# Transformer encoder layer: global and banded attention, then gated feed-forward

A Trainium2 kernel in Tile, and a series of changes to it. Each change is traced through the code, then its result is given.

`run` traces Python generators and lets `mix` interleave them: each turn it advances the stream whose share of its weight is smallest, until every stream is exhausted. `proj` and `evac` project row tiles, `heads` builds the transposed queries and keys, `bmax` and `battn` compute the banded heads, and `attn` computes the global heads from `K1`, `K2` and `V`. Those three buffers hold 16 key tiles in four quarters, and `load_kv(q)` fills one quarter from the DRAM buffers `K1D`, `K2D` and `VD`. TensorE does the matmuls, ScalarE and VectorE split values into high and low parts, and GpSimd adds and masks. Semaphores generated from the traced order of reads and writes order the engines and the DMAs, and a runtime flag selects `general`, which repeats the global attention with a score maximum.

## The inputs

The reference program's inputs, by name, type and shape:

~~~text
x: float32 [1, 2048, 1024]
norm_mix_pre: float32 [1, 1024]
w_in: float32 [1, 1024, 1536]
q_norm_a: float32 [1, 64]
k_norm_a: float32 [1, 64]
sink_b: float32 [1, 8]
group_norm_a: float32 [1, 512]
group_norm_b: float32 [1, 512]
w_out: float32 [1, 1024, 1024]
norm_mix_post: float32 [1, 1024]
norm_ffn_pre: float32 [1, 1024]
w_gate: float32 [1, 1024, 2816]
w_up: float32 [1, 1024, 2816]
w_down: float32 [1, 2816, 1024]
norm_ffn_post: float32 [1, 1024]
~~~

## The kernel

This version passes the check below. Parts that the changes do not touch are left out, as marked.

~~~python
from contextlib import ExitStack
import numpy as np
import concourse.bass as bass
import concourse.tile as tile
from concourse import mybir
from concourse.masks import make_identity
from concourse._compat import with_exitstack
F32 = mybir.dt.float32
F32R = mybir.dt.float32r
AF = mybir.ActivationFunctionType
ALU = mybir.AluOpType
AX = mybir.AxisListType
PSUM = bass.MemoryType.PSUM
DRAM = bass.MemoryType.DRAM
P = 128
S = 2048
D = 1024
NT = S // P
NK = D // P
HD = 64
DFF = 2816
NFF = DFF // P
CH = 512
NCH = S // CH
TPC = CH // P
EPS = 1e-6
SAFE_SCORE = 40.0
AHEAD = 3
LATE = 2
HP = 0
GAP = 400
LAG = AHEAD + LATE + 7
POOL_KT = tuple(k for k in range(NT) if k not in (7, 14, 15))
DVE_HI = ()
PREP_NS = 500
P1W = 18000
MX_NS = 200
TAILW = 18000
EARLY = 11
EARLY_NS = 3000
KV_NS = 3500
ES_ROW = 96
B0 = 432
BLAG = 2
PB = 2
GU_ORDER = (1, 6, 2, 7, 5, 4, 3)
FX_P = (1, 6)
W_BUFS = 5
WD_BUFS = 18
TAIL = 3
XR = 3
def f32(ap):
    return ap.bitcast(F32)
def r32(ap):
    return ap.bitcast(F32R)
ROWS = (slice(0, HD), slice(HD, P))
def mix(*streams):
    live = [[0.0, total, gen] for total, gen in streams]
    while live:
        s = min(live, key=lambda e: e[0] / e[1])
        try:
            s[0] += next(s[2])
        except StopIteration:
            live.remove(s)
def chain(*gens):
    for g in gens:
        yield from g
class Layer:
    def __init__(self, ctx, tc, ins, out):
# ... lines 70 to 73 left out
        dram = ctx.enter_context(tc.tile_pool(name="dram", bufs=1, space=DRAM))
        def scratch(name, shape, n):
            return [dram.tile(shape, F32, name=f"{name}{i}") for i in range(n)]
# ... lines 77 to 87 left out
        cp = ctx.enter_context(tc.tile_pool(name="const", bufs=1))
        self.sm = ctx.enter_context(tc.tile_pool(name="small", bufs=3))
        self.ident = cp.tile([P, P], F32, name="ident")
        make_identity(nc, self.ident)
        self.z1 = cp.tile([P, P], F32R, name="z1")
        nc.vector.memset(f32(self.z1)[:, 0:HD], 0.0)
        nc.vector.memset(f32(self.z1)[:, HD:P], 1.0)
        self.ones2 = cp.tile([P, 2], F32, name="ones2")
        nc.vector.memset(self.ones2, 1.0)
        self.mhalf = cp.tile([P, 16], F32, name="mhalf")
        nc.vector.memset(self.mhalf, -0.5)
        self.sink_b = cp.tile([P, 8], F32, name="sink_b")
        self.sink_c = cp.tile([8, 1], F32, name="sink_c")
        self.flag = cp.tile([1, 1], mybir.dt.int32, name="flag")
        self.gg = cp.tile([P, 8], F32, name="gg")
        self.gpre = cp.tile([P, NK], F32, name="gpre")
        self.gf = cp.tile([P, NK], F32, name="gf")
    def pool(self, name, bufs=1, side="left", psum=False):
        kw = {"space": PSUM} if psum else {}
        c = ExitStack()
        p = c.enter_context(self.tc.tile_pool(name=name, bufs=bufs, side=side, reuse_waits="tile", **kw))
        return p, c.close
    def load(self, dst, src, eng=None):
        (eng or self.nc.sync).dma_start(out=dst, in_=src)
    def bcast_row(self, dst, src):
        self.load(dst, src.partition_broadcast(P))
    def rsqrt(self, out, ssq, n, w):
        nc = self.nc
        ms = self.sm.tile([P, 16], F32, tag="ms", name="ms")
        nc.vector.tensor_scalar(ms[:, :w], ssq, 1.0 / n, EPS, op0=ALU.mult, op1=ALU.add)
        nc.gpsimd.tensor_tensor(out, ms[:, :w], self.mhalf[:, :w], op=ALU.pow)
    def bank(self, pool, tag, bufs=1):
        return pool.tile([P, 512], F32, tag=tag, bufs=bufs, name=tag)
    def mm_bank(self):
        return self.bank(self.ps, "mm", 3)
    def run(self):
        nc, tc = self.nc, self.tc
# ... lines 125 to 138 left out
        for g in (self.prep(0), self.prep(1)):
            for _ in g:
                pass
        mix((2 * 15552, self.proj((0, 1))), (24000, self.wait(20000, self.prep(2))))
        for t in range(2, NT):
            b = []
# ... lines 145 to 147 left out
            else:
                if t >= 3 and not last:
                    b += [self.battn(t - 3), self.bfin(t - 3)]
                b += [self.heads(t - 1)]
            b += [self.prep(t + 1)] if t + 1 < NT else []
            if not last:
                b += [self.bmax(t - 2)]
            mix((15552, self.proj((t,))), (P1W, chain(*b)))
        close_wq()
        close_pp()
        close_kv = self.open_kv(False)
        self.load_kv(0)
        b = chain(self.battn(NT - 4), self.bfin(NT - 4), self.bmax(NT - 3), self.battn(NT - 3),
                  self.heads(NT - 1), self.bfin(NT - 3))
        mix((24000, b), (24000, self.wait(EARLY_NS, self.take(EARLY))))
        self.load_kv(NT // 4 - 1)
        close_wp()
        self.ap, close_a = self.pool("ap", 2, side="right")
        tail = chain(self.bmax(NT - 2), self.battn(NT - 2), self.bfin(NT - 2),
                     self.bmax(NT - 1), self.battn(NT - 1), self.bfin(NT - 1))
        mix((TAILW, tail), (36000, self.take(32 + LAG)))
        close_b()
        self.rest(close_a, close_kv, close_ps)
        reg = nc.values_load(self.flag[0:1, 0:1], min_val=0, max_val=1)
        with tc.If(reg > 0):
            self.general()
    def general(self):
        self.ps, close_ps = self.pool("ps", psum=True)
        close_kv = self.open_kv(True)
        for q in range(NT // 4):
            self.load_kv(q)
        self.ap, close_a = self.pool("ap", 2, side="right")
        self.shifts()
        for _ in self.take(32 + LAG):
            pass
        self.rest(close_a, close_kv, close_ps)
    def rest(self, close_a, close_kv, close_ps):
# ... lines 185 to 188 left out
        for t in range(1, NT):
            side = [self.outproj(t - 1)]
            if t in early:
                side.append(self.ffn_prep(early[t], lambda: self.op.tile([P, D], F32, tag="xr", bufs=XR, name="xr"),
                                          lambda: self.bank(self.ps_a, "ow")))
            mix((33000, self.take(32 * t + 32 + LAG)), (11300 + 9 * GAP + 8 * PREP_NS * (len(side) - 1), chain(*side)))
        for _ in self.take(1 << 30):
            pass
        close_a()
# ... lines 198 to 211 left out
        NJ = NFF // 2
        for c in range(2):
            X = {}
            def sweep(c=c, X=X):
                for j in range(NJ):
                    yield from self.gate_up(c, j, X, j == 0)
            if c == 0:
                prep = chain(*(self.ffn_prep(t, self.st, self.gu_bank) for t in range(8, NT)))
                mix((NJ * 56 * 648, sweep()), (8 * 9 * PREP_NS, self.wait(3000, prep)))
            else:
                for _ in sweep():
# ... lines 223 to 226 left out
        self.gfp = self.fd.tile([P, D], F32, tag="gfp", bufs=1, name="gfp")
# ... lines 228 to 231 left out
        close_g()
    def wait(self, ns, gen):
        yield ns
        yield from gen
    def small_consts(self):
        nc = self.nc
        gains = self.sm.tile([1, 2, HD], F32, tag="gains", bufs=1, name="gains")
        big = self.sm.tile([1, 4], F32, tag="big", bufs=1, name="big")
# ... lines 240 to 253 left out
    def b_consts(self):
        nc, bp = self.nc, self.bp
        self.G = self.wp.tile([P, 2, 2, HD], F32, tag="G", bufs=1, name="G")
# ... lines 257 to 261 left out
        self.band = bp.tile([P, 3 * P], F32, tag="band", bufs=1, name="band")
# ... lines 263 to 267 left out
        self.VB = [bp.tile([P, 2, 2, P], F32R, tag=f"VB{r}", bufs=1, name=f"VB{r}") for r in range(self.NR)]
        self.K2B = [bp.tile([HD + 1, 2, P], F32R, tag=f"K2B{r}", bufs=1, name=f"K2B{r}") for r in range(self.NR)]
# ... lines 270 to 273 left out
        self.va = [self.wp.tile([P, 2, 192], F32R, tag=f"va{r}", bufs=1, name=f"va{r}") for r in range(1)]
        self.K2A = [self.wp.tile([HD + 1, 2, P], F32R, tag=f"K2A{r}", bufs=1, name=f"K2A{r}") for r in range(1)]
# ... lines 276 to 279 left out
    def load_w_in(self, k0, k1):
        nc, wp = self.nc, self.wp
        w_in = self.i["w_in"].rearrange("(k p) n -> p k n", p=P)
        if k0 == 0:
            self.w_hi = self.wq.tile([P, NK, 1536], F32R, tag="w_hi", bufs=1, name="w_hi")
            self.w_lo = self.wq.tile([P, NK, 1536], F32R, tag="w_lo", bufs=1, name="w_lo")
        for k in range(k0, k1):
            for n in range(3):
                raw = self.bp.tile([P, 512], F32, tag=("pf", "ph", "pl")[n], bufs=(2, PB, PB)[n], name="wraw")
# ... lines 289 to 302 left out
    def load_x(self, t):
        if t < NT and t not in self.xts:
            if t == 1:
                x_t = self.wp.tile([P, 2, 640], F32, tag="nat", bufs=1, name="x_t")
                x_t = x_t.rearrange("p a b -> p (a b)")[:, 0:D]
            else:
                x_t = self.wp.tile([P, D], F32, tag="x", bufs=1, name="x_t")
            self.load(x_t, self.i["x"][t * P:(t + 1) * P, :])
            self.xts[t] = x_t
    def prep(self, t):
# ... lines 313 to 315 left out
        tab = wp.tile([P, 4, HD], F32, tag="tab", name="tab")
        self.load(tab, self.i["rope"][t * P:(t + 1) * P])
        hl = []
        for h in range(2):
# ... lines 320 to 323 left out
            xh = wp.tile([P, 4, P], F32R, tag="xh", bufs=4, name="xh")
            xl = wp.tile([P, 4, P], F32R, tag="xl", bufs=4, name="xl")
# ... lines 326 to 330 left out
        ssq = sm.tile([P, 1], F32, tag="ssq", name="ssq")
        nc.scalar.activation(x_t, x_t, AF.Square, accum_out=ssq)
        rstd = sm.tile([P, 2], F32, tag="rstd", name="rstd")
        self.rsqrt(rstd[:, 0:1], ssq, D, 1)
        nc.vector.tensor_scalar(rstd[:, 1:2], rstd[:, 0:1], 0.125, None, op0=ALU.mult)
        TA = wp.tile([P, 2, 2, HD], F32, tag="TA", bufs=2, name="TA")
# ... lines 337 to 339 left out
    def proj(self, tiles):
# ... lines 341 to 344 left out
        for k in range(NK):
            for j, (wn, first, last) in enumerate(((0, True, False), (1, False, False), (0, False, True))):
                w = (self.w_hi, self.w_lo)[wn]
                for t in tiles:
                    lhs = self.pre[t][0][k // 4][j // 2][:, k % 4, :]
                    for n in range(3):
                        nc.tensor.matmul(pq[t][n], lhsT=lhs, rhs=w[:, k, n * 512:(n + 1) * 512],
                                         start=(k == 0 and first), stop=(k == NK - 1 and last))
                    yield 648
        for j, t in enumerate(tiles):
# ... lines 355 to 357 left out
    def evac(self, t, pq):
        nc = self.nc
        rstd = self.pre[t][1]
        nat = self.wp.tile([P, 2, 640], F32, tag="nat", bufs=1, name="nat")
        kv = pq[2].rearrange("p (a b) -> p a b", a=2)
        nc.scalar.activation(nat[:, 0, 0:512], pq[0], AF.Copy, scale=rstd[:, 0:1])
        nc.scalar.activation(nat[:, :, 512:640], kv[:, :, 0:P], AF.Copy, scale=rstd[:, 0:1])
        nc.scalar.activation(nat[:, 1, 0:512], pq[1], AF.Copy, scale=rstd[:, 1:2])
        va = self.va[0]
        vb = self.VB[t % self.NR]
        for j, hi, lo in ((0, va[:, :, HD:P], va[:, :, 0:HD]), (1, vb[:, :, 0, 0:HD], vb[:, :, 1, 0:HD])):
            src = kv[:, j, P:2 * P].rearrange("p (g d) -> p g d", g=2)
            nc.scalar.activation(hi, src, AF.Copy, scale=rstd[:, 0:1])
            nc.vector.scalar_tensor_tensor(lo, src, rstd[:, 0:1], f32(hi), op0=ALU.mult, op1=ALU.subtract)
        self.load(self.VD[t // 4][t % 4], f32(va))
        self.nat[t] = nat
    def late_rope(self, t):
        self.rope(t)
        return
        yield
    def rope(self, t):
# ... lines 379 to 383 left out
        sq = wp.tile([P, 640], F32, tag="rs", bufs=1, name="sq")
        nc.scalar.activation(sq, a, AF.Square)
        ss = sm.tile([P, 10], F32, tag="ss", name="ss")
        nc.vector.tensor_reduce(ss, sq.rearrange("p (h d) -> p h d", d=HD), axis=AX.X, op=ALU.add)
        f = sm.tile([P, 10], F32, tag="f", name="f")
        self.rsqrt(f, ss, HD, 10)
        res = []
        for grp in (1, 0):
# ... lines 392 to 394 left out
            rc = wp.tile([P, 640], F32, tag=f"rc{grp}", bufs=1, name="rc")
            rs = wp.tile([P, 640], F32, tag="rs", bufs=1, name="rs")
# ... lines 397 to 402 left out
            for hs, C, Sn in parts:
# ... lines 404 to 407 left out
                nc.vector.tensor_tensor(rs3[:, hs, 32:64], src[:, hs, 0:32],
                                        Sn[:, 32:64].unsqueeze(1).broadcast_to([P, n, 32]), op=ALU.mult)
            nc.vector.tensor_tensor(rc, rc, rs, op=ALU.add)
            res.append(rc3)
        self.roped = res[::-1]
    def heads(self, t):
        nc, wp, bp = self.nc, self.wp, self.bp
        ra, rb = self.roped
        RA = wp.tile([P, 2, 512], F32R, tag="RA", bufs=1, name="RA")
        RB = bp.tile([P, 2, 512], F32R, tag="RB", bufs=3, name="RB")
        tk = self.mm_bank()[:, 0:2 * P].rearrange("p (a c) -> p a c", a=2)
        for j, src in ((1, rb), (0, ra)):
            nc.tensor.transpose(out=tk[:, j, :], in_=src[:, 8:10, :].rearrange("p h d -> p (h d)"),
                                identity=self.ident)
        K1A = wp.tile([P, 2, P], F32R, tag="K1A", bufs=1, name="K1A")
        K2A = self.K2A[0]
        k2b = self.K2B[t % self.NR]
        dst = []
        for s in ((t - 4) // 4, t // 4, (t + 4) // 4):
            pos = t - (4 * s - 1)
            if 0 <= s < NT // 4 and 0 <= pos < 6:
                if s not in self.K1B:
                    self.K1B[s] = bp.tile([P, 2, 6 * P], F32R, tag="K1B", bufs=2, name="K1B")
                dst.append(self.K1B[s][:, :, pos * P:(pos + 1) * P])
        for g in range(2):
            for h in range(2):
                for d in dst:
                    nc.scalar.activation(d[ROWS[h], g, :], tk[ROWS[g], 1, :], AF.Copy)
                nc.scalar.activation(K1A[ROWS[h], g, :], tk[ROWS[g], 0, :], AF.Copy)
            nc.vector.tensor_tensor(k2b[0:HD, g, :], tk[ROWS[g], 1, :], f32(dst[0])[ROWS[g], g, :], op=ALU.subtract)
            nc.vector.tensor_tensor(K2A[0:HD, g, :], tk[ROWS[g], 0, :], f32(K1A)[ROWS[g], g, :], op=ALU.subtract)
        self.load(self.K1D[t // 4][t % 4], f32(K1A))
        self.load(self.K2D[t // 4][t % 4], f32(K2A))
        yield 218
        for src, R in ((rb, RB), (ra, RA)):
            tp = self.mm_bank()
            for p in range(4):
                nc.tensor.transpose(out=tp[:, p * P:(p + 1) * P],
                                    in_=src[:, 2 * p:2 * p + 2, :].rearrange("p h d -> p (h d)"), identity=self.ident)
            for g in range(2):
                nc.scalar.activation(R[ROWS[g], g, :], tp[ROWS[g]], AF.Copy)
                nc.vector.tensor_tensor(R[ROWS[1 - g], g, :], tp[ROWS[g]], f32(R)[ROWS[g], g, :], op=ALU.subtract)
            yield 436
        self.load(self.QA[t], f32(RA))
        self.RB[t] = RB
    def kwin(self, t, kb):
        pos = kb - (4 * (t // 4) - 1)
        return self.K1B[t // 4][:, :, pos * P:(pos + 1) * P]
    def bmax(self, t):
        nc, bp, sm = self.nc, self.bp, self.sm
        RB = self.RB[t]
        R2 = bp.tile([ES_ROW + 2, 2, 512], F32R, tag="R2B", bufs=1, name="R2B")
        for g in range(2):
            self.load(f32(R2)[0:HD, g, :], f32(RB)[ROWS[g], g, :])
        self.R2B[t] = R2
        lo = 1 if t == 0 else 0
        hi = 2 if t == NT - 1 else 3
        n = (hi - lo) * P
        s0 = (t % 4 + lo) * P
        seg = self.K1B[t // 4]
        mx = sm.tile([P, 8], F32, tag="mx", name="mx")
        for h in range(8):
            g, p = h // 4, h % 4
            sc = self.mm_bank()
            nc.tensor.matmul(sc[:, 0:n], lhsT=RB[:, g, p * P:(p + 1) * P], rhs=seg[:, g, s0:s0 + n],
                             start=True, stop=True)
            nc.vector.tensor_tensor_reduce(out=sc[:, 0:n], in0=sc[:, 0:n], in1=self.band[:, lo * P:hi * P],
                                           op0=ALU.add, op1=ALU.max, scale=1.0, scalar=-3.0e38,
                                           accum_out=mx[:, h:h + 1])
            yield 163
        nc.vector.tensor_tensor(mx, mx, self.sink_b, op=ALU.max)
        yield MX_NS
        tp = self.mm_bank()
        nc.tensor.transpose(out=tp[0:8, 0:P], in_=mx, identity=self.ident)
        mr = bp.tile([8, P], F32R, tag="mr", bufs=1, name="mr")
        nc.scalar.activation(mr, tp[0:8, 0:P], AF.Copy, scale=-1.0)
        es = bp.tile([8, P], F32, tag="es", bufs=1, name="es")
        nc.scalar.activation(es, f32(mr), AF.Exp, bias=self.sink_c)
        eh = bp.tile([8, 2, P], F32R, tag="eh", bufs=1, name="eh")
        nc.scalar.activation(eh[:, 0, :], es, AF.Copy)
        nc.vector.tensor_tensor(eh[:, 1, :], es, f32(eh)[:, 0, :], op=ALU.subtract)
        self.load(f32(R2)[HD:HD + 1].rearrange("o g (p c) -> o (g p) c", p=4), f32(mr))
        for j in range(2):
            self.load(f32(R2)[ES_ROW + j:ES_ROW + j + 1].rearrange("o g (p c) -> o (g p) c", p=4), f32(eh)[:, j, :])
        yield 109
    def battn(self, t):
        nc, bp = self.nc, self.bp
        RB, R2 = self.RB.pop(t), self.R2B.pop(t)
        kbs = [kb for kb in (t - 1, t, t + 1) if 0 <= kb < NT]
        units = [(g, kb) for g in range(2) for kb in kbs]
        oT = bp.tile([P, 512], F32, tag="oT", bufs=1, name="oT")
        den = bp.tile([P, 512], F32, tag="den", bufs=1, name="den")
        pend, O = {}, {}
        for u in range(len(units) + BLAG):
            if u < len(units):
                g, kb = units[u]
                sc = self.mm_bank()
                nc.tensor.matmul(sc, lhsT=self.kwin(t, kb)[:, g, :], rhs=RB[:, g, :], start=True, stop=False)
                nc.tensor.matmul(sc, lhsT=self.K2B[kb % self.NR][:, g, :], rhs=R2[0:HD + 1, g, :], start=False, stop=True)
                pf = bp.tile([P, 512], F32, tag="pf", bufs=2, name="pf")
                nc.scalar.activation(pf, sc, AF.Exp)
                if kb != t:
                    sg = 1 if kb > t else -1
                    pv = pf.rearrange("p (h c) -> p h c", h=4)
                    nc.gpsimd.affine_select(out=pv, in_=pv, pattern=[[0, 4], [sg, P]], compare_op=ALU.is_ge,
                                            fill=0.0, base=0, channel_multiplier=-sg)
                ph = bp.tile([P, 512], F32R, tag="ph", bufs=PB, name="ph")
                pl = bp.tile([P, 512], F32R, tag="pl", bufs=PB, name="pl")
                nc.scalar.activation(ph, pf, AF.Copy)
                nc.vector.tensor_tensor(pl, pf, f32(ph), op=ALU.subtract)
                pend[u] = ph, pl
                yield 432 if u >= BLAG else B0
            if u >= BLAG:
                g, kb = units[u - BLAG]
                ph, pl = pend.pop(u - BLAG)
                f, l = kb == kbs[0], kb == kbs[-1]
                if f:
                    O[g] = self.bank(self.ps, "oo", 2)
                V = self.VB[kb % self.NR]
                nc.tensor.matmul(O[g], lhsT=V[:, g, 0, :], rhs=ph, start=f, stop=False)
                nc.tensor.matmul(O[g], lhsT=V[:, g, 1, :], rhs=ph, start=False, stop=False)
                nc.tensor.matmul(O[g], lhsT=V[:, g, 0, :], rhs=pl, start=False, stop=False)
                if l:
                    nc.tensor.matmul(O[g], lhsT=self.z1[ES_ROW:ES_ROW + 2, :], rhs=R2[ES_ROW:ES_ROW + 2, g, :],
                                     start=False, stop=True)
                    nc.scalar.activation(den[ROWS[g]], O[g][HD:P], AF.Copy)
                    nc.scalar.activation(oT[ROWS[g]], O[g][0:HD], AF.Copy)
                yield 648
        self.bend = oT, den
    def bfin(self, t):
        oT, den = self.bend
        for j in range(4):
            self.normalize(oT, den, j)
            yield 200
        self.load(self.OB[t], oT)
    def open_kv(self, general):
        self.shifted = general
        self.ps_a, self.close_pa = self.pool("ps_a", psum=True, side="right")
        self.stream = self.attn()
        self.unit = 0
        self.kv, close_kv = self.pool("kv", 2, side="right")
        ap = self.kv
        self.K1 = ap.tile([P, NT, 2, P], F32R, tag="K1", bufs=1, name="K1")
        self.K2 = ap.tile([HD + 1, NT, 2, P], F32R, tag="K2", bufs=1, name="K2")
        self.V = ap.tile([P, NT, 2, 192], F32R, tag="V", bufs=1, name="V")
        self.qt, self.fin = {}, {}
        self.nxy, self.ns = 0, 0
        self.kv_done = set()
        self.load_q(0)
        return close_kv
    def load_kv(self, q):
        if q in self.kv_done:
            return
        self.kv_done.add(q)
        ts = slice(4 * q, 4 * q + 4)
        self.load(f32(self.K1)[:, ts], self.K1D[q].rearrange("t p g c -> p t g c"))
        self.load(f32(self.K2)[:, ts], self.K2D[q].rearrange("t p g c -> p t g c"))
        self.load(f32(self.V)[:, ts], self.VD[q].rearrange("t p g c -> p t g c"))
    def shifts(self):
        nc, ap, sm = self.nc, self.ap, self.sm
        for t in range(NT):
            RA = [self.kv.tile([P, 512], F32R, tag="pha", bufs=6, name="RAs") for g in range(2)]
            for g in range(2):
                self.load(f32(RA[g]), self.QA[t][:, g, :])
            mx = sm.tile([P, 8, 4], F32, tag="mx4", name="mx4")
            for h in range(8):
                g, p = h // 4, h % 4
                for q in range(4):
                    sc = self.mm_bank()
                    nc.tensor.matmul(sc.rearrange("p (t c) -> p t c", t=4), lhsT=RA[g][:, p * P:(p + 1) * P],
                                     rhs=self.K1[:, 4 * q:4 * q + 4, g, :], start=True, stop=True)
                    nc.vector.tensor_reduce(mx[:, h, q:q + 1], sc, axis=AX.X, op=ALU.max)
            m1 = sm.tile([P, 8], F32, tag="mx", name="m1")
            nc.vector.tensor_reduce(m1, mx, axis=AX.X, op=ALU.max)
            tp = self.mm_bank()
            nc.tensor.transpose(out=tp[0:8, 0:P], in_=m1, identity=self.ident)
            mr = sm.tile([8, P], F32R, tag="mrs", bufs=1, name="mrs")
            nc.scalar.activation(mr, tp[0:8, 0:P], AF.Copy, scale=-1.0)
            self.load(self.SH[t], f32(mr))
        self.load_shift(0)
    def load_q(self, t):
        if t >= NT or t in self.qt:
            return
        R1 = self.kv.tile([P, 2, 512], F32R, tag="R1", name="R1")
        R2 = self.kv.tile([HD + 1, 2, 512], F32R, tag="R2", name="R2")
        self.load(f32(R1), self.QA[t])
        for g in range(2):
            self.load(f32(R2)[0:HD, g, :], self.QA[t][ROWS[g], g, :])
        self.qt[t] = R1, R2
        if t > 0 and self.shifted:
            self.load_shift(t)
    def load_shift(self, t):
        self.load(f32(self.qt[t][1])[HD:HD + 1].rearrange("o g (p c) -> o (g p) c", p=4),
                  self.SH[t].rearrange("(o h) c -> o h c", o=1))
    def s_bank(self, t):
        self.ns += 1
        if t == 0:
            return self.bank(self.ps_a, "ow") if self.ns % 2 == 0 else self.mm_bank()
        return self.bank(self.ps_a, "a1") if self.ns % 4 == 0 else self.mm_bank()
    def xy_banks(self, t):
        if t == 0:
            return [self.bank(self.ps_a, "a1"), self.bank(self.ps_a, "a2")]
        r = []
        for _ in range(2):
            r.append(self.bank(self.ps_a, "a2") if self.nxy % 3 == 2 else self.bank(self.ps, "oo", 2))
            self.nxy += 1
        return r
    def take(self, stop):
        while self.unit < stop:
            try:
                with self.tc.high_priority(offset=HP):
                    c = next(self.stream)
            except StopIteration:
                return
            yield c
    def normalize(self, o, den, j):
        cs = slice(j * P, (j + 1) * P)
        self.nc.vector.reciprocal(den[:, cs], den[:, cs])
        self.nc.vector.tensor_tensor(o[:, cs], o[:, cs], den[:, cs], op=ALU.mult)
    def attn(self):
        nc = self.nc
        units = [(t, g, kt) for t in range(NT) for g in range(2) for kt in range(NT)]
        pend, acc, XY, out, later, norm = {}, {}, {}, {}, {}, {}
        for u in range(len(units) + AHEAD + LATE + 6):
            self.unit = u
            if u < len(units):
                t, g, kt = units[u]
                if g == 0 and kt == 8:
                    self.qt.pop(t - 1, None)
                    self.load_q(t + 1)
                if t == g == 0 and kt % 4 == 0 and kt < 8:
                    self.load_kv(kt // 4)
                    self.load_kv(kt // 4 + 1)
                R1, R2 = self.qt[t]
                sc = self.s_bank(t)
                nc.tensor.matmul(sc, lhsT=self.K1[:, kt, g, :], rhs=R1[:, g, :], start=True, stop=False)
                n = HD + 1 if self.shifted else HD
                nc.tensor.matmul(sc, lhsT=self.K2[0:n, kt, g, :], rhs=R2[0:n, g, :], start=False, stop=True)
                nc.scalar.activation(sc, sc, AF.Exp)
                ph = self.kv.tile([P, 512], F32R, tag="pha", bufs=6, name="pha")
                pl = self.kv.tile([P, 512], F32R, tag="pla", bufs=4, name="pla")
                if kt in DVE_HI:
                    nc.vector.tensor_copy(ph, sc)
                else:
                    nc.scalar.activation(ph, sc, AF.Copy)
                nc.vector.tensor_tensor(pl, sc, f32(ph), op=ALU.subtract)
                if kt in POOL_KT:
# ... lines 655 to 657 left out
                    elif a.dtype == F32R:
                        acc[t, g] = self.kv.tile([P, 512], F32, tag="acc", name="acc")
                        nc.gpsimd.tensor_tensor(acc[t, g], f32(a), f32(ph), op=ALU.add)
                    else:
                        nc.gpsimd.tensor_tensor(a, a, f32(ph), op=ALU.add)
                pend[u] = ph, pl
                yield 432
            if 0 <= u - AHEAD < len(units):
                t, g, kt = units[u - AHEAD]
                ph, pl = pend.pop(u - AHEAD)
                f, l = kt == 0, kt == NT - 1
                if f:
                    XY[t, g] = self.xy_banks(t)
                X, Y = XY[t, g]
                nc.tensor.matmul(X, lhsT=self.V[:, kt, g, 0:P], rhs=ph, start=f, stop=l)
                nc.tensor.matmul(Y, lhsT=self.V[:, kt, g, HD:192], rhs=pl, start=f, stop=False)
                if kt not in POOL_KT:
                    nc.tensor.matmul(Y, lhsT=self.z1, rhs=ph, start=False, stop=False)
                if l:
                    if g == 0:
                        out[t] = (self.ap.tile([P, 512], F32, tag="oa", bufs=2, name="oa"),
                                  self.ap.tile([P, 512], F32, tag="dena", bufs=1, name="dena"))
                    oa = out[t][0]
                    nc.scalar.activation(oa[ROWS[g]], X[HD:P], AF.Copy)
                    nc.vector.tensor_tensor(oa[ROWS[g]], X[0:HD], oa[ROWS[g]], op=ALU.add)
                    later[u + LATE] = t, g
                yield 432
            if u in later:
                t, g = later.pop(u)
                oa, den = out[t]
                X, Y = XY.pop((t, g))
                a = acc.pop((t, g))
                ah = self.ap.tile([P, 512], F32R, tag="aha", bufs=1, name="aha")
                al = self.ap.tile([P, 512], F32R, tag="ala", bufs=1, name="ala")
# ... lines 692 to 695 left out
                nc.scalar.activation(den[ROWS[g]], Y[HD:P], AF.Copy)
                nc.vector.tensor_tensor(oa[ROWS[g]], Y[0:HD], oa[ROWS[g]], op=ALU.add)
                if g == 1:
                    norm[u + 1] = t, oa, den, 0
# ... lines 700 to 707 left out
    def load_w_out(self):
        nc, op = self.nc, self.op
        self.wo_hi = op.tile([P, 8, D], F32R, tag="wo_hi", bufs=1, name="wo_hi")
        self.wo_lo = op.tile([P, 8, D], F32R, tag="wo_lo", bufs=1, name="wo_lo")
        for j in range(8):
            raw = op.tile([P, D], F32, tag="xr", bufs=XR, name="woraw")
            for h in range(2):
                r0 = 512 * (j // 4) + 256 * h + HD * (j % 4)
                self.load(raw[ROWS[h]], self.i["w_out"][r0:r0 + HD])
            nc.scalar.activation(self.wo_hi[:, j], raw, AF.Copy, scale=self.gg[:, j:j + 1])
            nc.vector.scalar_tensor_tensor(self.wo_lo[:, j], raw, self.gg[:, j:j + 1], f32(self.wo_hi[:, j]),
                                           op0=ALU.mult, op1=ALU.subtract)
    def outproj(self, t):
        nc, op, sm = self.nc, self.op, self.sm
        ob = op.tile([P, 512], F32, tag="ob", bufs=1, name="ob")
# ... lines 723 to 725 left out
        for j, o in ((1, ob), (0, self.fin.pop(t))):
            h_ = op.tile([P, 512], F32R, tag="oh", name="oh")
            l_ = op.tile([P, 512], F32R, tag="ol", name="ol")
# ... lines 729 to 732 left out
            sq = op.tile([P, 512], F32, tag="sqo", bufs=1, name="sqo")
            nc.scalar.activation(sq, o, AF.Square)
            yield GAP
            rd = op.tile([P, P], F32, tag="rd", bufs=1, name="rd")
            nc.vector.tensor_reduce(rd, sq.rearrange("p (h c) -> p c h", h=4), axis=AX.X, op=ALU.add)
            nc.tensor.matmul(gs[:, 2 * j:2 * j + 2], lhsT=rd, rhs=self.ones2, start=True, stop=True)
            hl.append((h_, l_))
            yield 430
        hl = hl[::-1]
        rg = sm.tile([P, 4], F32, tag="rg", name="rg")
        self.rsqrt(rg, gs[:, 0:4], 512, 4)
        mix_ = op.tile([P, D], F32, tag="mix", bufs=1, name="mix")
        for n in range(2):
            cs = slice(n * 512, (n + 1) * 512)
            for j in range(2):
# ... lines 748 to 760 left out
                else:
                    nc.vector.scalar_tensor_tensor(mix_[:, cs], ps, rg[:, 2:3], mix_[:, cs],
                                                   op0=ALU.mult, op1=ALU.add)
                yield GAP
        self.load(self.MX[t], mix_)
    def ffn_consts(self, pool):
        self.gpost = pool.tile([P, D], F32, tag="gpost", bufs=1, name="gpost")
        self.bcast_row(self.gpost, self.i["norm_mix_post"])
    def ffn_prep(self, t, tile, bank):
# ... lines 770 to 776 left out
        s2 = sm.tile([P, 2], F32, tag="s2", name="s2")
        r2 = sm.tile([P, 2], F32, tag="r2", name="r2")
# ... lines 779 to 782 left out
        yield PREP_NS
        nc.vector.tensor_tensor(x_t, x_t, m_t, op=ALU.add)
        self.load(self.X2[t], x_t)
        yield PREP_NS
# ... lines 787 to 800 left out
        if not late:
            self.load(self.XA[c][q], xv)
            return
        self.load(self.XB[c][q][:, 0], xv[:, 1])
        xo = tile()
        ov = xo.rearrange("p (s k c) -> p s k c", s=2, k=4)
        self.load(ov, self.XA[c][q])
        T = nc.gpsimd.tensor_tensor
# ... lines 809 to 816 left out
    X_SRC = {1: (0, 0), 2: (0, 1), 3: (1, 0), 7: (1, 1), 6: (1, 2), 5: (1, 3), 4: (1, 4)}
    def x_combo(self, c, p):
        nc = self.nc
        pool = self.fx if p in FX_P else self.fl
        xh = pool.tile([P, 4, CH], F32R, tag=f"xh{p}", bufs=1, name=f"xh{p}")
        xl = pool.tile([P, 4, CH], F32R, tag=f"xl{p}", bufs=1, name=f"xl{p}")
        b, s = self.X_SRC[p]
        for h in range(2):
# ... lines 825 to 830 left out
            for q in range(2):
                nc.scalar.activation(hi[:, q], st[:, q], AF.Copy)
                nc.vector.tensor_tensor(lo[:, q], st[:, q], f32(hi[:, q]), op=ALU.subtract)
        return xh, xl
    def st(self):
        return self.fl.tile([P, D], F32, tag="st", bufs=4, name="st")
    def w_load(self, w, j):
        nc, fx = self.nc, self.fx
        raw = fx.tile([P, NK, 2 * P], F32, tag="wraw", bufs=2, name="wraw")
        self.load(raw, w[:, :, 2 * P * j:2 * P * (j + 1)])
        A = {(r, s): raw[:, 4 * s:4 * s + 4, r * P:(r + 1) * P] for r in (0, 1) for s in (0, 1)}
        S = {i: fx.tile([P, 4, P], F32, tag=f"s{i}", bufs=1, name=f"s{i}") for i in range(1, 5)}
        self.sums(nc.gpsimd, S, A[0, 0], A[0, 1], A[1, 0], A[1, 1])
        return {1: A[0, 0], 2: A[0, 1], 3: S[4], 4: A[1, 1], 5: S[1], 6: S[2], 7: S[3]}
    def sums(self, eng, S, a11, a12, a21, a22):
        eng.tensor_tensor(S[1], a21, a22, op=ALU.add)
        eng.tensor_tensor(S[2], S[1], a11, op=ALU.subtract)
        eng.tensor_tensor(S[3], a11, a21, op=ALU.subtract)
        eng.tensor_tensor(S[4], a12, S[2], op=ALU.subtract)
    def gate_up(self, c, j, X, fresh):
        nc, fx = self.nc, self.fx
        gate = {}
        for u, w in enumerate((self.wg, self.wu)):
            ops = self.w_load(w, j)
            o = {}
            def sb(name, bufs):
                return fx.tile([P, CH], F32, tag=f"{name}{u}", bufs=bufs, name=name)
            def done(key, src):
                if u == 0:
                    nc.scalar.activation(o[key], src, AF.Silu)
                    gate[key] = o[key]
                else:
                    eng = nc.vector if key in ("11", "12") else nc.gpsimd
                    eng.tensor_tensor(gate[key], gate[key], src, op=ALU.mult)
            for p in GU_ORDER:
                if fresh and u == 0:
                    X[p] = self.x_combo(c, p)
                xh, xl = X[p]
                wh = fx.tile([P, 4, P], F32R, tag="wh", bufs=W_BUFS, name="wh")
                wl = fx.tile([P, 4, P], F32R, tag="wl", bufs=W_BUFS, name="wl")
# ... lines 871 to 881 left out
                elif p == 6:
                    o["12"] = sb("c12", 2 - u)
                    nc.vector.tensor_tensor(o["12"], ps, o["11"], op=ALU.add)
                elif p == 7:
                    o["21"] = sb("c21", 2 - u)
                    nc.vector.tensor_tensor(o["21"], ps, o["12"], op=ALU.add)
                elif p == 5:
                    o["22"] = sb("c22", 2 - u)
                    nc.vector.tensor_tensor(o["22"], ps, o["21"], op=ALU.add)
                    nc.vector.tensor_tensor(o["12"], ps, o["12"], op=ALU.add)
                    done("22", o["22"])
                elif p == 4:
                    nc.vector.tensor_tensor(o["21"], o["21"], ps, op=ALU.subtract)
                    done("21", o["21"])
                elif p == 3:
                    nc.vector.tensor_tensor(o["12"], ps, o["12"], op=ALU.add)
                    done("12", o["12"])
                elif p == 2:
                    nc.vector.tensor_tensor(o["11"], ps, o["11"], op=ALU.add)
                    done("11", o["11"])
        S = dict(zip((1, 2, 3, 4), (o["11"], o["12"], o["21"], o["22"])))
# ... lines 903 to 905 left out
    def gu_bank(self):
        self.ngu += 1
        return self.bank(self.ps_g, "gu", 5) if self.ngu % 8 < 5 else self.bank(self.ps_h, "gv", 3)
    NJ = NFF // 2
    B_SRC = {1: (0, 0), 2: (1, 0), 3: (1, 1)}
    def wd_quarter(self, j, r, n):
        st = self.fd.tile([P, CH], F32, tag="wdr", bufs=4, name="wdr")
        f = 2 * j + r
        self.load(st, self.i["w_down"][f * P:(f + 1) * P, n * CH:(n + 1) * CH])
        return st
    def wd_combo(self, p, j):
        nc, fd = self.nc, self.fd
        if p in self.B_SRC:
            src = self.wd_quarter(j, *self.B_SRC[p])
        elif p == 5:
            src = self.T[j] = fd.tile([P, CH], F32, tag=f"T{j}", bufs=1, name=f"T{j}")
# ... lines 922 to 931 left out
        wh = fd.tile([P, CH], F32R, tag="wdh", bufs=WD_BUFS, name="wdh")
        wl = fd.tile([P, CH], F32R, tag="wdl", bufs=WD_BUFS, name="wdl")
        nc.scalar.activation(wh, src, AF.Copy)
        nc.vector.tensor_tensor(wl, src, f32(wh), op=ALU.subtract)
        return wh, wl
    def a_combo(self, p, c, j):
        nc, fd = self.nc, self.fd
        st = fd.tile([P, CH], F32, tag="ar", bufs=3, name="ar")
        self.load(st, self.AC[c][j][:, p - 1])
        ah = fd.tile([P, CH], F32R, tag="ah", bufs=4, name="ah")
        al = fd.tile([P, CH], F32R, tag="al", bufs=4, name="al")
        nc.scalar.activation(ah, st, AF.Copy)
        nc.vector.tensor_tensor(al, st, f32(ah), op=ALU.subtract)
        return ah, al
    def down_product(self, p, c, W, last=False):
        nc = self.nc
# ... lines 948 to 950 left out
        for j1 in ends:
# ... lines 952 to 962 left out
            j0 = j1
        return acc
    def down(self):
        nc, fd = self.nc, self.fd
        self.T, W = {}, {}
        C = [[fd.tile([P, 4, CH], F32, tag=f"C{c}{i}", bufs=1, name=f"C{c}{i}") for i in range(4)] for c in range(2)]
        V = nc.vector.tensor_tensor
        for p in (1, 5, 6, 7, 4):
            for c in range(2):
                acc = self.down_product(p, c, W)
                p1, p5, u2, u4 = C[c]
                for i in range(4):
# ... lines 975 to 979 left out
                    elif p == 6:
                        V(u2[:, i], a, p1[:, i], op=ALU.add)
                        V(u4[:, i], u2[:, i], p5[:, i], op=ALU.add)
                    elif p == 7:
                        V(u2[:, i], a, u2[:, i], op=ALU.add)
                        V(p5[:, i], u2[:, i], p5[:, i], op=ALU.add)
                    else:
                        V(u2[:, i], u2[:, i], a, op=ALU.subtract)
            W = {}
        for c in range(2):
            p1, c22, c21, u4 = C[c]
            acc = self.down_product(3, c, W)
            for i in range(4):
                V(u4[:, i], acc[i], u4[:, i], op=ALU.add)
            for i in range(4):
                self.finish(8 * c + 4 + i, c21[:, i], c22[:, i])
        W = {}
        for c in range(2):
            p1, c22, c21, u4 = C[c]
            acc = self.down_product(2, c, W, last=(c == 1))
            for i in range(4):
                V(p1[:, i], acc[i], p1[:, i], op=ALU.add)
                self.finish(8 * c + i, p1[:, i], u4[:, i])
    def finish(self, t, y0, y1):
        nc, fd, sm = self.nc, self.fd, self.sm
        x_t = fd.tile([P, D], F32, tag="x2", bufs=2, name="x2f")
        self.load(x_t, self.X2[t])
        sq = sm.tile([P, 2], F32, tag="fsq", name="fsq")
        s1 = sm.tile([P, 1], F32, tag="fs1", name="fs1")
        r = sm.tile([P, 1], F32, tag="fr", name="fr")
        for n, y in enumerate((y0, y1)):
            junk = fd.tile([P, CH], F32, tag="junk", bufs=1, name="junkf")
            nc.scalar.activation(junk, y, AF.Square, accum_out=sq[:, n:n + 1])
        nc.vector.tensor_tensor(s1, sq[:, 0:1], sq[:, 1:2], op=ALU.add)
        self.rsqrt(r, s1, D, 1)
        for n, y in enumerate((y0, y1)):
            cs = slice(n * CH, (n + 1) * CH)
            nc.vector.scalar_tensor_tensor(y, y, r, self.gfp[:, cs], op0=ALU.mult, op1=ALU.mult)
            nc.gpsimd.tensor_tensor(x_t[:, cs], x_t[:, cs], y, op=ALU.add)
        self.load(self.out[t * P:(t + 1) * P, :], x_t)
@with_exitstack
def encoder_layer(ctx: ExitStack, tc: tile.TileContext, ins, out):
    Layer(ctx, tc, ins, out).run()
_INS = ["x", "norm_mix_pre", "w_in", "q_norm_a", "k_norm_a", "sink_b", "group_norm_a", "group_norm_b", "w_out",
        "norm_mix_post", "norm_ffn_pre", "w_gate", "w_up", "w_down", "norm_ffn_post"]
def rope_tables():
    rows = S // 64
    row = np.repeat(np.arange(rows, dtype=np.float32), 64)
    col = np.tile(np.arange(64, dtype=np.float32), rows)
# ... lines 1029 to 1033 left out
    for j, ang in ((0, ang_a), (2, ang_b)):
        c, s = np.cos(ang.astype(np.float64)), np.sin(ang.astype(np.float64))
        t[:, j] = np.concatenate([c, c], axis=-1)
        t[:, j + 1] = np.concatenate([-s, s], axis=-1)
    return t
def kernel(**inputs):
    import concourse.bacc as _bacc
# ... lines 1041 to 1047 left out
    for name in _INS + ["rope"]:
        a = arrays[f"in_{name}_dram"]
        args[name] = nc.dram_tensor(f"in_{name}_dram", a.shape, mybir.dt.from_np(a.dtype), kind="ExternalInput").ap()
    out = nc.dram_tensor("out_0_dram", (S, D), F32, kind="ExternalOutput").ap()
    with tile.TileContext(nc) as tc:
        encoder_layer(tc, args, out)
    r = _run(nc, [arrays], core_ids=[0])
    return r.results[0]["out_0_dram"].reshape(1, S, D)
~~~

## The check

Each version is built for the chip and then run in the instruction-level simulator with its race detector on. The run must end, and the outputs must be finite and agree with the reference within bounds. A version can fail by a data race (a PSUM bank conflict among them), a semaphore race, a deadlock, NaN or inf, wrong values, a read of memory that it has not written, or a refusal by the build. The simulator fills memory that was never written with NaN and refuses most reads of bytes that still belong to an earlier tile. Tile gives a tile its slot at its first write; tiles of one tag take their slots in the order in which the code first writes them, while other ready work may be reordered; a deadlock over slots is found when the kernel is built.

## Change 1, to the kernel above

~~~diff
--- before.py
+++ after.py
@@ -556,9 +556,6 @@
         self.load_q(0)
         return close_kv
     def load_kv(self, q):
-        if q in self.kv_done:
-            return
-        self.kv_done.add(q)
         ts = slice(4 * q, 4 * q + 4)
         self.load(f32(self.K1)[:, ts], self.K1D[q].rearrange("t p g c -> p t g c"))
         self.load(f32(self.K2)[:, ts], self.K2D[q].rearrange("t p g c -> p t g c"))
~~~

The change removes the `kv_done` test from `load_kv`, so that each call issues its three loads into `K1`, `K2` and `V`, whether or not the quarter was loaded earlier. Two things are to be checked: whether every repeated load is ordered against the `attn` matmuls that read the same quarter, and whether `K1D`, `K2D` and `VD` hold that quarter's final rows at each call.

`attn` calls `load_kv` only at `t == g == 0`: for quarters 0 and 1 at `kt` 0, and for 1 and 2 at `kt` 4. Each call stands above that step's score matmuls, so in the first pass quarters 0 and 1 are loaded twice before `kt` 0 and `kt` 4 first read them. In `general`, `shifts` reads `K1` between the loads there and the repeats in `attn`. `K1`, `K2` and `V` are single tiles, so a repeat takes no slot. It is tracked as a write behind recorded accesses and ahead of later matmuls, with semaphore waits. The Trainium skill's page "DMA: Bandwidth & Descriptors" names the completion semaphore as what orders dependent DMAs.

`heads(t)` stores `K1D[t // 4][t % 4]` and its `K2D` row; `evac(t)` stores the `VD` row. Quarters 0 to 2 need tiles 0 to 11, and the loop reaches `heads(14)` before `open_kv(False)`. Quarter 3 is loaded after `mix` has drained `heads(NT - 1)`. Nothing rewrites these rows afterwards, so a repeat brings identical values.

Verdict: it passes the check.

Result: the version passed the check.

## Change 2, to the kernel above

~~~diff
--- before.py
+++ after.py
@@ -36,7 +36,7 @@
 P1W = 18000
 MX_NS = 200
 TAILW = 18000
-EARLY = 11
+EARLY = 12
 EARLY_NS = 3000
 KV_NS = 3500
 ES_ROW = 96
~~~

The change raises `EARLY` from 11 to 12, so that `take(EARLY)` advances the `attn` stream further beside the last banded tiles. Two things are to be checked: whether every `kt` whose scores `take(EARLY)` emits lies in a quarter of `K1` and `K2` that `load_kv` has already written, and whether no step taken there reaches `self.ap` before that pool is opened.

`attn` sets `self.unit = u` at the top of a step and first yields after that step's score matmuls. `take(stop)` calls `next` while `self.unit < stop`, so, unless the stream ends, it returns only once the scores of unit `stop` have been emitted. With `EARLY = 12` that unit is `t` 0, `g` 0, `kt` 12. The loads traced by then are quarter 0 in `run` and quarters 1 and 2 in `attn`, which cover `kt` 0 to 11.

`kt` 12 is the first tile of quarter 3. Its load, `self.load_kv(NT // 4 - 1)`, stands after the `mix` that drains `take(EARLY)`. The matmul with `lhsT=self.K1[:, kt, g, :]` is thus traced before the write, and tracking holds the load behind that read.

`self.ap` is first used under `if l:`, where `u - AHEAD` is 15 and `u` is 18, so that place holds. The `K1` matmul breaks first: it reads bytes that `K1` has never written, in a pool opened after `close_wq()`. The `K2` matmul behind it has the same fault.

Verdict: it reads memory that it has not written, or goes out of bounds.

Result: the version read memory that it had not written, or went out of bounds.

~~~text
RuntimeError: Attempt to read data for sbuf tensor K1_4910 (id: 710) accessed memory that's potentially conflicting with
  - w_hi_231 (line 284, id: 18)
~~~

## Change 3, on top of change 1

~~~diff
--- before.py
+++ after.py
@@ -159,7 +159,8 @@
         self.load_kv(0)
         b = chain(self.battn(NT - 4), self.bfin(NT - 4), self.bmax(NT - 3), self.battn(NT - 3),
                   self.heads(NT - 1), self.bfin(NT - 3))
-        mix((24000, b), (24000, self.wait(EARLY_NS, self.take(EARLY))))
+        kv = self.rest_kv()
+        mix((24000, b), (24000, self.wait(EARLY_NS, self.take(EARLY))), (24000, kv))
         self.load_kv(NT // 4 - 1)
         close_wp()
         self.ap, close_a = self.pool("ap", 2, side="right")
@@ -552,7 +553,6 @@
         self.V = ap.tile([P, NT, 2, 192], F32R, tag="V", bufs=1, name="V")
         self.qt, self.fin = {}, {}
         self.nxy, self.ns = 0, 0
-        self.kv_done = set()
         self.load_q(0)
         return close_kv
     def load_kv(self, q):
@@ -560,6 +560,10 @@
         self.load(f32(self.K1)[:, ts], self.K1D[q].rearrange("t p g c -> p t g c"))
         self.load(f32(self.K2)[:, ts], self.K2D[q].rearrange("t p g c -> p t g c"))
         self.load(f32(self.V)[:, ts], self.VD[q].rearrange("t p g c -> p t g c"))
+    def rest_kv(self):
+        for q in range(1, NT // 4 - 1):
+            self.load_kv(q)
+            yield KV_NS
     def shifts(self):
         nc, ap, sm = self.nc, self.ap, self.sm
         for t in range(NT):
@@ -632,9 +636,6 @@
                 if g == 0 and kt == 8:
                     self.qt.pop(t - 1, None)
                     self.load_q(t + 1)
-                if t == g == 0 and kt % 4 == 0 and kt < 8:
-                    self.load_kv(kt // 4)
-                    self.load_kv(kt // 4 + 1)
                 R1, R2 = self.qt[t]
                 sc = self.s_bank(t)
                 nc.tensor.matmul(sc, lhsT=self.K1[:, kt, g, :], rhs=R1[:, g, :], start=True, stop=False)
~~~

The change moves the loading of quarters 1 and 2 from `attn` into a new generator, `rest_kv`, which `mix` runs as a third stream, and drops the `kv_done` set. Two things are to be checked: whether `mix` issues `load_kv(1)` and `load_kv(2)` before `attn` emits its first read of each quarter, and whether the `general` path still loads every quarter before its reads.

All three streams weigh 24000, so `mix` compares plain sums and gives ties to the earlier stream. `b` steps first, then `wait` yields 3000 without touching `attn`, and then `rest_kv`, still at 0, issues `load_kv(1)` and stands at 3500. No unit has been emitted, so quarter 1 precedes its first reader, `kt` 4. The `take` stream moves from 3000 to 3432 and 3864 by two yields of 432. Above 3500 it cannot be chosen until `rest_kv` has issued `load_kv(2)`. At most `kt` 0 and 1 are emitted by then, well before `kt` 8. `load_kv(0)` stands above `mix`, and `take(11)` ends with the scores of `kt` 11, so quarter 3 is still loaded ahead of its readers.

`general` calls `load_kv(q)` for `q` in `range(NT // 4)`, all four quarters, before `shifts` and `take`. It needs no load inside `attn`. `load_kv` in the version it starts from no longer reads `kv_done`, so removing the set leaves no dangling use.

Verdict: it passes the check.

Result: the version passed the check.

## Change 4, on top of change 3

~~~diff
--- before.py
+++ after.py
@@ -161,7 +161,6 @@
                   self.heads(NT - 1), self.bfin(NT - 3))
         kv = self.rest_kv()
         mix((24000, b), (24000, self.wait(EARLY_NS, self.take(EARLY))), (24000, kv))
-        self.load_kv(NT // 4 - 1)
         close_wp()
         self.ap, close_a = self.pool("ap", 2, side="right")
         tail = chain(self.bmax(NT - 2), self.battn(NT - 2), self.bfin(NT - 2),
@@ -561,7 +560,7 @@
         self.load(f32(self.K2)[:, ts], self.K2D[q].rearrange("t p g c -> p t g c"))
         self.load(f32(self.V)[:, ts], self.VD[q].rearrange("t p g c -> p t g c"))
     def rest_kv(self):
-        for q in range(1, NT // 4 - 1):
+        for q in range(1, NT // 4):
             self.load_kv(q)
             yield KV_NS
     def shifts(self):
~~~

The change drops the separate `load_kv(NT // 4 - 1)` after `mix` and extends `rest_kv` to load that last quarter inside `mix`. Two things are to be checked: whether the units that `take` emits read the last quarter of `K1`, `K2` and `V` only after its load, and whether `heads(NT - 1)` has written its rows of `K1D` and `K2D` before `rest_kv` loads that quarter.

`take(EARLY)` with `EARLY = 11` ends after the scores of `kt` 11, the last tile of quarter 2. `kt` 12 is first read by `take(32 + LAG)`, after `mix` has drained `rest_kv`. The reads of quarter 3 in `K1`, `K2` and `V` therefore follow its load.

`rest_kv` stands at 7000 after two yields of `KV_NS` and issues `load_kv(3)` at its next turn. Until then `b` is chosen only while its sum is at most 7000, and its largest step is 648, so it is at most 7648 at that moment. In `b`, `battn(12)` yields 6 × 432 + 6 × 648 = 6480 and `bfin(12)` yields 800. `bmax(13)` yields 8 × 163 + 200 + 109 = 1613 and `battn(13)` another 6480. `heads(15)` starts at 15373.

The read of `K1D[3]` is thus traced before the store to `K1D[3][3]`, and tracking keeps the store behind it. Rows 0 to 2 come from `heads(12)` to `heads(14)`; the fourth, a quarter of the buffer, is unwritten and holds the fill. `K2D[3]`, loaded next, has the same gap, and no later call in this pass reloads the quarter.

Verdict: it produces NaN or inf.

Result: the version produced NaN or inf.

~~~text
NonfiniteError: K1D3_76 has 32768 nan elements, 25%
~~~
